# A change to a kernel

A Trainium2 kernel in Tile. Each change is traced through the code before it is run; then its result is given, and at the end why.

## The inputs

From the reference program:

~~~python
D_MODEL = 1024
BATCH = 1
SEQ = 512
DEPTH = 1
GRID_W = 64
D_MIX = 256
N_BRANCH = 4
EPS = 1e-6
HY_ORDER = 2
HY_SHORT = 3
HY_BANDS = 16
HY_EMB = 2 * HY_BANDS + 1
HY_FFN = 64
HY_TARGET = 1e-2
HY_FAST_DECAY = 0.3
HY_SLOW_DECAY = 1.5
FN_GROUPS = 4
MLA_HEADS = 4
MLA_NOPE = 64
MLA_ROPE = 32
MLA_V = 64
MLA_Q_RANK = 256
MLA_KV_RANK = 128
ROPE_THETA = 10000.0
Q_BLOCK = 128
NA_HEADS = 4
NA_HEAD_DIM = D_MIX // NA_HEADS
NA_WIN_R = 8
NA_WIN_C = 16
N_EXPERTS = 16
EC_CAPACITY_FACTOR = 2
D_FF_EXPERT = 1024
PLE_DIM = 256
HY_COLS = 3 * D_MIX
FN_COLS = D_MIX
NA_COLS = 3 * D_MIX
GATE_COLS = N_BRANCH * D_MODEL
IN_SIZES = (HY_COLS, FN_COLS, MLA_Q_RANK, MLA_KV_RANK, MLA_ROPE, NA_COLS, GATE_COLS)
IN_COLS = sum(IN_SIZES)
kernel_name = "hybrid_hyena_fnet_mla_natten_ec_moe_encoder"
~~~

The reference program's inputs, by name, type and shape:

~~~text
x: float32 [1, 512, 1024]
p: float32 [1, 1, 512, 256]
norm1_g: float32 [1, 1024]
w_in: float32 [1, 1024, 6304]
b_gate: float32 [1, 4096]
hy_conv_w: float32 [1, 3, 768]
hy_conv_b: float32 [1, 768]
hf_w1: float32 [1, 33, 64]
hf_b1: float32 [1, 64]
hf_freq: float32 [1, 2, 64]
hf_w2: float32 [1, 64, 64]
hf_b2: float32 [1, 64]
hf_w3: float32 [1, 64, 1024]
hy_skip: float32 [1, 2, 256]
q_norm_g: float32 [1, 256]
w_uq: float32 [1, 256, 384]
kv_norm_g: float32 [1, 128]
w_ukv: float32 [1, 128, 512]
rpb: float32 [1, 4, 15, 31]
w_br: float32 [1, 4, 256, 1024]
w_out: float32 [1, 1024, 1024]
norm2_g: float32 [1, 1024]
w_router: float32 [1, 1024, 16]
w_e_gate: float32 [1, 16, 1024, 1024]
w_e_up: float32 [1, 16, 1024, 1024]
w_e_down: float32 [1, 16, 1024, 1024]
norm3_g: float32 [1, 1024]
w_ple_gate: float32 [1, 1024, 1024]
w_ple_proj: float32 [1, 256, 1024]
final_g: float32 [1024]
~~~

## The kernel

This version passes the check below. Parts that the changes do not touch are left out, as marked.

~~~python
import math
from contextlib import ExitStack, contextmanager
import numpy as np
import concourse.bass as bass
from concourse import mybir
F32 = mybir.dt.float32
F32R = mybir.dt.float32r
I32 = mybir.dt.int32
U32 = mybir.dt.uint32
AF = mybir.ActivationFunctionType
ALU = mybir.AluOpType
AX = mybir.AxisListType
PSUM = bass.MemoryType.PSUM
DRAM = bass.MemoryType.DRAM
D = 1024
T = 512
R, C = 8, 64
NE, CAP = 16, 64
EPS = 1e-6
NEG = -1.0e30
TWO_PI_1 = 6.28125
TWO_PI_2 = float(np.float32(2 * math.pi - 6.28125))
TWO_PI_3 = float(np.float32(2 * math.pi - 6.28125 - float(np.float32(2 * math.pi - 6.28125))))
MAGIC = 12582912.0
PI_CLAMP = 3.1415925
TP = np.arange(T)
NAT = (TP % R) * C + TP // R
PAR = np.array([r * C + 2 * c2 + par for par in range(2) for c2 in range(32) for r in range(8)])
NW = 18
BIG = 10
HEAP = 26
MB = 11
EP = 9
NP = 14
LP = 100
FN = (2, 4)
XW = (0, 3)
SQP = (0, 2)
LB, LS, LC = 100, 0, 100
JOBS = {0: [("b", LB, 1), ("b", LB, 2)], 1: [("s", LS, 0), ("b", LB, 3)], 2: [("c", LC, 0)], 3: [("s", LS, 1)], 4: [("c", LC, 1)], 5: [("s", LS, 2)], 6: [("c", LC, 2)], 7: [("s", LS, 3)], 8: [("c", LC, 3)], 9: [("s", LS, 4)], 10: [("c", LC, 4)], 11: [("s", LS, 5)], 12: [("c", LC, 5)], 13: [("s", LS, 6)], }
KS = 4
SOLO = (14, 15)
TPOOL = 1
NB0 = 1
SM = {}
def _smalls_layout():
    off = 0
    for name, n in (("g1", 8), ("bg", 32), ("cw0", 6), ("cw1", 6), ("cw2", 6), ("cb", 6), ("sk", 4), ("qg", 2),
                    ("kg", 1), ("g3", 8), ("g2", 8), ("fr0", 1), ("fr1", 1), ("fb1", 1), ("fb2", 1)):
        SM[name] = (off, n)
        off += n
    return off
NSM = _smalls_layout()
def shape_constants():
# ... lines 55 to 78 left out
    c["c_rope"] = np.stack([np.tile(co, (4, 1)), np.tile(si, (4, 1))], axis=1)
    t01 = np.linspace(0.0, 1.0, T, dtype=f32)
    bands = np.linspace(1e-4, 15, 16, dtype=f32)
    za = ((f32(2.0 * math.pi) * np.arange(T, dtype=f32))[:, None] * bands).astype(f32) / f32(T)
    z = np.concatenate([t01[:, None], np.cos(za.astype(np.float64)), -np.sin(za.astype(np.float64))], axis=1)
    c["c_z"] = z[PAR].T
    mx, mn = math.log(1e-2) / 0.3, math.log(1e-2) / 1.5
    dl = np.abs(np.linspace(mn, mx, 256, dtype=f32))
    win = np.exp(-(t01[:, None] * dl).astype(np.float64))
    wb = win.copy()
    wb[0] = 0.0
    c["c_win"] = np.stack([win, wb], axis=1)[PAR].reshape(4, 128, 512).transpose(1, 0, 2)
    q = np.arange(128)
    cl, rq = q // 8, q % 8
    masks = []
    for typ, c0, k0, nk in ((0, 0, 0, 24), (1, 16, 8, 32), (2, 48, 40, 24)):
        cq = c0 + cl
        cs = np.clip(cq - 8, 0, 48)
        ck = k0 + np.arange(nk)
        ok = (ck[None, :] >= cs[:, None]) & (ck[None, :] < cs[:, None] + 16)
        masks.append(np.repeat(np.where(ok, 0.0, NEG), 8, axis=1))
    c["c_mask"] = np.concatenate(masks, axis=1)
    c["c_id"] = np.eye(128)
    c["c_rev"] = np.kron(np.eye(2), np.eye(64)[::-1])
    c["c_nat"] = np.tile(NAT[None, :], (128, 1))
    return {k: np.ascontiguousarray(v, dtype=np.float32) for k, v in c.items()}
def layouts(inp):
    a = {k: np.asarray(v) for k, v in inp.items()}
    x = a["x"][0]
    o = {"x": x}
    o["xT"] = x[NAT].T.reshape(8, 128, T).transpose(1, 0, 2)
    w = a["w_in"][0]
    cols = list(range(0, 768)) + list(range(768, 1024)) + list(range(1024, 1280)) + list(range(1280, 1408))
    pe = np.arange(1408, 1440)
    sw = np.concatenate([pe[16:], pe[:16]])
    cols += list(pe) + list(sw) + list(pe) + list(sw)
    cols += list(range(1440, 2208)) + list(range(2208, 6304))
    wt = w[:, cols].reshape(8, 128, 50, 128).transpose(2, 1, 0, 3).reshape(50, 128, 1024)
    o["w_in"] = wt
    o["w_br"] = a["w_br"][0].reshape(4, 2, 128, 8, 128).transpose(0, 3, 2, 1, 4).reshape(32, 128, 256)
    wuq = a["w_uq"][0].reshape(256, 4, 96)
    nope = wuq[:, :, :64].reshape(256, 256)
    pe = wuq[:, :, 64:]
    pes = np.concatenate([pe[:, :, 16:], pe[:, :, :16]], axis=2)
    wq = np.concatenate([nope, pe.reshape(256, 128), pes.reshape(256, 128)], axis=1)
    o["w_uq"] = wq.reshape(2, 128, 512).transpose(1, 0, 2)
    wkv = a["w_ukv"][0].reshape(128, 4, 128)
    o["w_ukv"] = np.concatenate([wkv[:, :, :64].reshape(128, 256), wkv[:, :, 64:].reshape(128, 256)], axis=1)
    rp = a["rpb"][0]
    pad = np.zeros((4, 15 * 31 + 128), np.float32)
    pad[:, 64:64 + 465] = rp.reshape(4, 465)
    q = np.arange(128)
    cl, rq = q // 8, q % 8
    m, rk = np.arange(32), np.arange(8)
    idx = 64 + (rk[None, None, :] - rq[:, None, None] + 7) * 31 + (m[None, :, None] + 7 - cl[:, None, None])
    o["rpb"] = pad[:, idx].transpose(1, 0, 2, 3).reshape(128, 4, 256)
    o["w_out"] = a["w_out"][0].reshape(4, 2, 128, 2, 512).transpose(3, 0, 2, 1, 4).reshape(8, 128, 1024)
    sm = np.zeros((128, NSM), np.float32)
    def put(name, v):
        off, n = SM[name]
        v = np.asarray(v).reshape(n, -1).T
        sm[:v.shape[0], off:off + n] = v
    put("g1", a["norm1_g"][0])
    put("bg", a["b_gate"][0])
    for i in range(3):
        put(f"cw{i}", a["hy_conv_w"][0, i])
    put("cb", a["hy_conv_b"][0])
    put("sk", a["hy_skip"][0])
    put("qg", a["q_norm_g"][0])
    put("kg", a["kv_norm_g"][0])
    put("g3", a["norm3_g"][0])
    put("g2", a["norm2_g"][0])
    put("fr0", a["hf_freq"][0, 0])
    put("fr1", a["hf_freq"][0, 1])
    put("fb1", a["hf_b1"][0])
    put("fb2", a["hf_b2"][0])
    o["sm"] = sm
    o["hf_w1"] = a["hf_w1"][0]
    o["hf_w2"] = a["hf_w2"][0]
    o["hf_w3"] = a["hf_w3"][0]
    o["g2b"] = a["norm2_g"]
    o["gfb"] = a["final_g"][None]
    o["p"] = a["p"][0, 0]
    o["w_router"] = a["w_router"][0].reshape(8, 128, 16).transpose(1, 0, 2)
    o["w_e_gate"] = a["w_e_gate"][0]
    o["w_e_up"] = a["w_e_up"][0]
    o["w_e_down"] = a["w_e_down"][0]
    o["w_ple_gate"] = a["w_ple_gate"][0].reshape(8, 128, 1024)
    o["w_ple_proj"] = a["w_ple_proj"][0].reshape(2, 128, 1024)
    o["pT"] = a["p"][0, 0][NAT].T.reshape(2, 128, T).transpose(1, 0, 2)
    o = {k: np.ascontiguousarray(v) for k, v in o.items()}
    o.update(shape_constants())
    return o
def body(tc, nc, A, out, dbg=None, stop=None):
    with ExitStack() as ctx:
        _body(ctx, tc, nc, A, out, dbg or {}, stop)
def _body(ctx, tc, nc, A, out, dbg, stop):
    act, dve, pool, pe, sp = nc.scalar, nc.vector, nc.gpsimd, nc.tensor, nc.sync
    def tap(name, ap, idx=None):
        if name in dbg:
            sp.dma_start(dbg[name] if idx is None else dbg[name][idx], ap)
    p0 = ctx.enter_context(tc.tile_pool(name="p0", bufs=1))
    dram = ctx.enter_context(tc.tile_pool(name="dram", bufs=1, space=DRAM))
    psum = ctx.enter_context(tc.tile_pool(name="psum", bufs=1, space=PSUM))
    NBANK = {"mm": 2, "pj": 1, "y": 1, "b": 2, "t": 2}
    def ps(tag):
        return psum.tile([128, 512], F32, name=f"ps_{tag}", tag=tag, bufs=NBANK[tag])
    sm = p0.tile([128, NSM], F32, name="sm")
    act.dma_start(sm, A["sm"])
    ident = p0.tile([128, 128], F32, name="ident")
    ones = p0.tile([128, 1], F32, name="ones")
    dve.memset(ones, 1.0)
    rfil = p0.tile([128, 4], F32, name="rfil")
    tiny = ctx.enter_context(tc.tile_pool(name="tiny", bufs=1))
    rbs = p0.tile([128, 512], F32, name="rbs")
    def S(name, i=0):
        o, n = SM[name]
        return sm[:, o + i:o + i + 1]
    hbg = p0.tile([128, 32], F32, name="hbg")
    dve.tensor_scalar(hbg, sm[:, SM["bg"][0]:SM["bg"][0] + 32], 0.5, None, op0=ALU.mult)
    def small(n, tag, dt=F32, bufs=8):
        return tiny.tile([128, 16], dt, name=tag, tag=tag, bufs=bufs)[:, :n]
    def rows(ap, b):
        return bass.AP(tensor=ap.tensor, offset=ap.offset + b * 16 * D, ap=[[D, 16], [C * D, 8], [1, D]])
    def rstd(v, scale, out=None, tag="r"):
        n = v.shape[1]
        ve = small(n, tag + "v", bufs=2)
        dve.tensor_scalar(ve, v, scale, EPS, op0=ALU.mult, op1=ALU.add)
        i = small(n, tag + "i", I32, bufs=2)
        dve.tensor_scalar(i, ve.bitcast(I32), 1, None, op0=ALU.arith_shift_right)
        dve.tensor_scalar(i, i, -1.0, 1597463007.0, op0=ALU.mult, op1=ALU.add)
        y = i.bitcast(F32)
        t = small(n, tag + "t", bufs=2)
        for it in range(3):
            dve.tensor_mul(t, y, y)
            dve.scalar_tensor_tensor(t, t, -0.5, ve, op0=ALU.mult, op1=ALU.mult)
            if it == 2:
                y2 = out if out is not None else small(n, tag + "o", bufs=2)
            else:
                y2 = y
            dve.scalar_tensor_tensor(y2, t, 1.5, y, op0=ALU.add, op1=ALU.mult)
            y = y2
        return y
    def row_bcast(r, tag="b"):
        p = ps(tag)
        for b in range(4):
            pe.matmul(p[:, b * 128:(b + 1) * 128], r[:, b:b + 1].to_broadcast([128, 128]), ident,
                      start=True, stop=True)
        return p
    ring = ctx.enter_context(tc.tile_pool(name="ring", bufs=6))
    mpool = ctx.enter_context(tc.tile_pool(name="mp", bufs=1))
    def MT(name, dt=F32):
        return mpool.tile([128, 512], dt, name=name, tag="m", bufs=MB)
    def YT(name, dt=F32R):
        return mpool.tile([128, 512], dt, name=name, tag="y", bufs=8)
    ctxL = ctx.enter_context(ExitStack())
    ctxR = ctx.enter_context(ExitStack())
    hpool = ctxL.enter_context(tc.tile_pool(name="hT", bufs=1))
    wsp = ctxL.enter_context(tc.tile_pool(name="wsplit", bufs=2))
    gp = ctxL.enter_context(tc.tile_pool(name="gp", bufs=1))
    rb = ctxL.enter_context(tc.tile_pool(name="rb", bufs=4))
    ctxB = ctxR.enter_context(ExitStack())
    pin = ctxB.enter_context(tc.tile_pool(name="pin", bufs=8, side="right"))
    heap = ctxB.enter_context(tc.tile_pool(name="heap", bufs=HEAP, side="right"))
    def H(name, dt=F32):
        return heap.tile([128, 512], dt, name=name, tag="h")
    def PIN(name):
        return pin.tile([128, 512], F32, name=name, tag="p")
    def U_():
        return gp.tile([128, 528], F32, name="U", tag="U", bufs=2)
    wq = {}
    def wload(key, src):
        t = ring.tile([128, 1024], F32, name="w", tag="w")
        sp.dma_start(t, src)
        wq[key] = t
    def wsplit(key):
        raw = wq.pop(key)
        hi = wsp.tile([128, 1024], F32R, name="whi", tag="whi")
        act.copy(hi, raw)
        lo = wsp.tile([128, 1024], F32R, name="wlo", tag="wlo")
        dve.tensor_sub(lo, raw, hi.bitcast(F32))
        return hi, lo
    def split(name, v, alloc=H, eng=dve):
        n, w = v.shape
        hi = (YT if name == "ht" else alloc)(name + "h", F32R)[0:n, 0:w]
        lo = (YT if name == "P" else MT if name == "M" else alloc)(name + "l", F32R)[0:n, 0:w]
        act.copy(hi, v)
        eng.tensor_sub(lo, v, hi.bitcast(F32))
        return hi, lo
    def mms(p, w, ws, m, ms, start, stop):
        mm3(p, w[0][:, ws], w[1][:, ws], m[0][:, ms], m[1][:, ms], start, stop)
    act.dma_start(ident, A["c_id"])
    zt = H("zt")
    act.dma_start(zt[0:33], A["c_z"])
    w1 = H("w1")
    act.dma_start(w1[0:33, 0:64], A["hf_w1"])
    act.dma_start(w1[0:64, 64:128], A["hf_w2"])
    hhi = [hpool.tile([128, 512], F32R, name=f"hhi{k}") for k in range(8)]
    hlo = [hpool.tile([128, 512], F32R, name=f"hlo{k}") for k in range(8)]
    xt_ = []
    for i in range(4):
        t = ring.tile([128, 1024], F32, name="w", tag="w")
        sp.dma_start(t.rearrange("p (k t) -> p k t", k=2), A["xT"][:, 2 * i:2 * i + 2])
        if i in XW:
            wload(XW.index(i), A["w_in"][XW.index(i)])
        xt_.append(t)
    w01 = []
    for k in range(8):
        x = xt_[k // 2][:, (k % 2) * 512:(k % 2 + 1) * 512]
        act.activation(hhi[k], x, AF.Copy, scale=S("g1", k))
        dve.scalar_tensor_tensor(hlo[k], x, S("g1", k), hhi[k].bitcast(F32), op0=ALU.mult, op1=ALU.subtract)
        if k == 1:
            w01.append(wsplit(0))
    w01.append(wsplit(1))
    sq = None
    for k in range(8):
        x = xt_[k // 2][:, (k % 2) * 512:(k % 2 + 1) * 512]
        s2 = H("sq")
        if k in SQP:
            pool.tensor_mul(s2, x, x)
        else:
            act.activation(s2, x, AF.Square)
        if sq is None:
            sq = s2
        else:
            dve.tensor_add(sq, sq, s2)
    w3 = [H("w3a"), H("w3b")]
    for o in range(2):
        sp.dma_start(w3[o][0:64], A["hf_w3"][:, o * 512:(o + 1) * 512])
    win = []
    for i in range(4):
        t = YT("win", F32)
        sp.dma_start(t, A["c_win"][:, i])
        win.append(t)
    wload(2, A["w_in"][2])
    ht = []
    for i in range(4):
        t = H("ht")
        sp.dma_start(t, A["c_ht"][i])
        ht.append(t)
    for m in range(3, 6):
        wload(m, A["w_in"][m])
    p = ps("t")
    for b in range(4):
        pe.matmul(p[:, b:b + 1], sq[:, b * 128:(b + 1) * 128], ones, start=True, stop=True)
    act.copy(rbs, row_bcast(rstd(p[:, 0:4], 1.0 / D)))
    def sin_layer(p, fr, fb):
        a = H("sa")[0:64]
        dve.tensor_scalar(a, p, S(fb)[0:64], S(fr)[0:64], op0=ALU.add, op1=ALU.mult)
        k = H("sk")[0:64]
        dve.tensor_scalar(k, a, 1.0 / (2 * math.pi), MAGIC, op0=ALU.mult, op1=ALU.add)
        dve.tensor_scalar(k, k, MAGIC, None, op0=ALU.subtract)
        for c in (TWO_PI_1, TWO_PI_2, TWO_PI_3):
            dve.scalar_tensor_tensor(a, k, -c, a, op0=ALU.mult, op1=ALU.add)
        dve.tensor_scalar(a, a, PI_CLAMP, -PI_CLAMP, op0=ALU.min, op1=ALU.max)
        act.activation(a, a, AF.Sin)
        return a
    def mm3(p, whi, wlo, mhi, mlo, start, stop):
        pe.matmul(p, whi, mhi, start=start, stop=False)
        pe.matmul(p, whi, mlo, start=False, stop=False)
        pe.matmul(p, wlo, mhi, start=False, stop=stop)
    def proj(whi, wlo):
        p = ps("mm")
        for k in range(8):
            s = slice(k * 128, (k + 1) * 128)
            mm3(p, whi[:, s], wlo[:, s], hhi[k], hlo[k], k == 0, k == 7)
        return p
    def proj_in(m, dst, view=None):
        p = proj(*(w01[m] if m < 2 else wsplit(m)))
        if view is None:
            dve.tensor_mul(dst, p, rbs)
        else:
            dve.tensor_mul(view(dst), p.rearrange("p (c a r) -> p a c r", a=2, r=8),
                           rbs.rearrange("p (c a r) -> p a c r", a=2, r=8))
    UC = []
    for m in range(6):
        U = U_()
        dve.memset(U[:, 0:1], 0.0)
        dve.memset(U[:, 527:528], 0.0)
        proj_in(m, U[:, 8:520])
        dve.tensor_copy(U[:, 1:8], U[:, 512:519])
        dve.tensor_copy(U[:, 520:527], U[:, 9:16])
        t1 = H("c1")
        act.activation(t1, U[:, 8:520], AF.Identity, bias=S("cb", m), scale=S("cw1", m))
        dve.scalar_tensor_tensor(t1, U[:, 0:512], S("cw0", m), t1, op0=ALU.mult, op1=ALU.add)
        uc = H("uc")
        ov = uc.rearrange("p (a c r) -> p a c r", a=2, r=8)
        u2 = U[:, 16:528].rearrange("p (c a r) -> p a c r", a=2, r=8)
        t2 = t1.rearrange("p (c a r) -> p a c r", a=2, r=8)
        for par in range(2):
            dve.scalar_tensor_tensor(ov[:, par], u2[:, par], S("cw2", m), t2[:, par], op0=ALU.mult, op1=ALU.add)
        tap("uc", uc, m)
        UC.append(uc)
        if m == FN[0]:
            p = ps("b")
            pe.matmul(p[0:64], w1[0:33, 0:64], zt[0:33], start=True, stop=True)
            h1 = sin_layer(p[0:64], "fr0", "fb1")
        if m == FN[1]:
            p = ps("b")
            pe.matmul(p[0:64], w1[0:64, 64:128], h1, start=True, stop=True)
            h2 = sin_layer(p[0:64], "fr1", "fb2")
    ht = [split("ht", t) for t in ht]
    Pt, Mt = [], []
    prs = ps("t")
    for i in range(4):
        fb = []
        for o in range(2):
            p = ps("b")
            pe.matmul(p, h2[:, i * 128:(i + 1) * 128], w3[o][0:64], start=True, stop=True)
            f = H("fb")
            dve.tensor_mul(f, p, win[i])
            fb.append(f)
        P_, M_, Q_ = H("P"), H("M"), H("Q")
        for o in range(2):
            s = slice(o * 256, (o + 1) * 256)
            dve.tensor_add(P_[:, s], fb[o][:, 0:256], fb[o][:, 256:512])
            dve.tensor_sub(M_[:, s], fb[o][:, 0:256], fb[o][:, 256:512])
            act.activation(fb[o], fb[o], AF.Square)
            pool.tensor_add(Q_[:, s], fb[o][:, 0:256], fb[o][:, 256:512])
        Pt.append(split("P", P_, eng=dve))
        Mt.append(split("M", M_, eng=dve))
        for j in range(4):
            pe.matmul(prs[:, i * 4 + j:i * 4 + j + 1], Q_[:, j * 128:(j + 1) * 128], ones, start=True, stop=True)
    q4 = small(16, "q4", bufs=1)
    act.copy(q4, prs[:, 0:16])
    rq = small(4, "rq", bufs=1)
    dve.tensor_reduce(rq, q4.rearrange("p (i j) -> p j i", i=4), axis=AX.X, op=ALU.add)
    rstd(rq, 1.0, out=rfil)
    tap("rfil", rfil)
    KR, KI = [], []
    for fc in range(2):
        fs = slice(fc * 128, (fc + 1) * 128)
        fi = slice(256 + fc * 128, 256 + (fc + 1) * 128)
        for src, sl, dst in ((Pt, fs, KR), (Mt, fi, KI)):
            pr = []
            for par in (1, 0):
                p = ps("b")
                for j in range(2):
                    mms(p, ht[par * 2 + j], sl, src[par * 2 + j], slice(0, 512), j == 0, j == 1)
                if par:
                    od = H("od")
                    act.copy(od, p)
            kk = [MT("K0"), MT("K1")]
            dve.tensor_add(kk[0], p, od)
            dve.tensor_sub(kk[1], p, od)
            dst.append(kk)
    if stop == "filter":
        return
    hi_t = []
    for fc in range(2):
        r = []
        for tab in range(2):
            t = H("hi")
            sp.dma_start(t, A["c_hi"][fc, :, tab])
            r.append(t)
        hi_t.append(r)
    def long_conv(z, o):
        zt = []
        for par in range(2):
            p = ps("t")
            for j in range(2):
                for c in range(2):
                    pe.transpose(p[:, j * 256 + c * 128:j * 256 + (c + 1) * 128],
                                 z[c][:, par * 256 + j * 128:par * 256 + (j + 1) * 128], ident)
            zt.append(split("zt", p))
        Aq, Wq = [], []
        for fc in range(2):
            zz = []
            for tab in range(2):
                sl = slice(tab * 256 + fc * 128, tab * 256 + (fc + 1) * 128)
                p = ps("b")
                for par in range(2):
                    for j in range(2):
                        mms(p[:, par * 256:(par + 1) * 256], ht[par * 2 + j], sl, zt[par],
                            slice(j * 256, (j + 1) * 256), j == 0, j == 1)
                od = H("od")
                act.copy(od[:, 0:256], p[:, 256:512])
                q = H("ZZ")
                dve.tensor_add(q[:, 0:256], p[:, 0:256], od[:, 0:256])
                dve.tensor_sub(q[:, 256:512], p[:, 0:256], od[:, 0:256])
                zz.append(q)
            zr, zi = zz
            s = slice(o * 256, (o + 1) * 256)
            y, m1 = H("yy"), H("m1")
            for h in range(2):
                hs = slice(h * 256, (h + 1) * 256)
                kr, ki = KR[fc][h][:, s], KI[fc][h][:, s]
                dve.tensor_mul(y[:, hs], zr[:, hs], kr)
                dve.tensor_mul(m1[:, hs], zi[:, hs], ki)
                dve.tensor_mul(zr[:, hs], zr[:, hs], ki)
                dve.tensor_mul(zi[:, hs], zi[:, hs], kr)
            dve.tensor_sub(y, y, m1)
            dve.tensor_add(zr, zr, zi)
            a_, w_ = H("AA"), H("WW")
            for t, v in ((a_, y), (w_, zr)):
                dve.tensor_add(t[:, 0:256], v[:, 0:256], v[:, 256:512])
                dve.tensor_sub(t[:, 256:512], v[:, 0:256], v[:, 256:512])
            Aq.append(a_)
            Wq.append(w_)
        res = []
        for c in range(2):
            p = ps("b")
            for par in range(2):
                n = 0
                for fc in range(2):
                    for tab, src in ((0, Aq), (1, Wq)):
                        pe.matmul(p[:, par * 256:(par + 1) * 256],
                                  src[fc][:, par * 256 + c * 128:par * 256 + (c + 1) * 128],
                                  hi_t[fc][tab][:, par * 256:(par + 1) * 256], start=n == 0, stop=n == 3)
                        n += 1
            t = H("cv")
            act.activation(t, p, AF.Identity, bias=0.0, scale=rfil[:, o * 2 + c:o * 2 + c + 1])
            dve.scalar_tensor_tensor(t, z[c], S("sk", o * 2 + c), t, op0=ALU.mult, op1=ALU.add)
            res.append(t)
        return res
    Y = {}
    @contextmanager
    def later(n):
        c = tc.cur_priority
        tc.cur_priority = c + n
        yield
        if not n:
            return
        tc.cur_priority = c
    def put_y(n, c, t):
        if "y" in dbg:
            t2 = H("ytap")
            act.copy(t2, t)
            tap("y", t2, n * 2 + c)
        hi = YT("yh")
        act.copy(hi, t)
        lo = YT("yl")
        dve.tensor_sub(lo, t, hi.bitcast(F32))
        Y[n, c] = hi, lo
    z = UC[4:6]
    cv = long_conv(z, 0)
    z = []
    for c in range(2):
        t = H("z1")
        dve.tensor_mul(t, cv[c], UC[c])
        z.append(t)
    cv = long_conv(z, 1)
    for c in range(2):
        t = H("yt")
        dve.tensor_mul(t.rearrange("p (c a r) -> p a c r", a=2, r=8),
                       cv[c].rearrange("p (a c r) -> p a c r", a=2, r=8),
                       UC[2 + c].rearrange("p (a c r) -> p a c r", a=2, r=8))
        put_y(0, c, t)
    M = [MT(f"M{d}") for d in range(8)]
    first = [True] * 8
    def gates(n):
        wbr = []
        for d in range(8):
            wload(("g", n, d), A["w_in"][18 + n * 8 + d])
            t = rb.tile([128, 256], F32, name="wb", tag="wb")
            sp.dma_start(t, A["w_br"][n * 8 + d])
            wbr.append(t)
        for d in range(8):
            bh = rb.tile([128, 256], F32R, name="bh", tag="bh", bufs=2)
            act.copy(bh, wbr[d])
            bl = rb.tile([128, 256], F32R, name="bl", tag="bl", bufs=2)
            dve.tensor_sub(bl, wbr[d], bh.bitcast(F32))
            p = proj(*wsplit(("g", n, d)))
            g = gp.tile([128, 512], F32, name="sg", tag="sg", bufs=3)
            dve.tensor_mul(g, p, rbs)
            act.activation(g, g, AF.Tanh, bias=hbg[:, n * 8 + d:n * 8 + d + 1], scale=0.5)
            q = ps("pj")
            for c in range(2):
                s = slice(c * 128, (c + 1) * 128)
                mm3(q, bh[:, s], bl[:, s], Y[n, c][0], Y[n, c][1], c == 0, c == 1)
            if first[d]:
                dve.scalar_tensor_tensor(M[d], g, 1.0, q, op0=ALU.add, op1=ALU.mult)
                first[d] = False
            else:
                dve.scalar_tensor_tensor(g, g, 1.0, q, op0=ALU.add, op1=ALU.mult)
                dve.tensor_add(M[d], M[d], g)
    if stop == "hyena":
        return
    for m in range(12, 18):
        wload(m, A["w_in"][m])
    rpb = [H("rpb0"), H("rpb1")]
    for i in range(2):
        sp.dma_start(rpb[i].rearrange("p (h m) -> p h m", h=2), A["rpb"][:, 2 * i:2 * i + 2])
    mk = [H("mk0"), H("mk1")]
    sp.dma_start(mk[0][:, 0:448], A["c_mask"][:, 0:448])
    sp.dma_start(mk[1][:, 0:192], A["c_mask"][:, 448:640])
    BM = {}
    for typ, (m0, nk, mt, mo) in enumerate(((64, 192, 0, 0), (0, 256, 0, 192), (0, 192, 1, 0))):
        for pair in range(2):
            t = H("BM")
            for hh in range(2):
                pool.tensor_add(t[:, hh * nk:(hh + 1) * nk], rpb[pair][:, hh * 256 + m0:hh * 256 + m0 + nk],
                                mk[mt][:, mo:mo + nk])
            BM[typ, pair] = t
    na = []
    for i in range(6):
        t = PIN("na")
        proj_in(12 + i, t)
        na.append(t)
    vch = []
    p = ps("t")
    vt = H("vch")
    for c in range(2):
        pe.transpose(p[:, c * 128:(c + 1) * 128], na[4 + c][:, 0:128], ident)
        pe.transpose(p[:, 256 + c * 128:256 + (c + 1) * 128], na[4 + c][:, 384:512], ident)
    act.copy(vt[0:64, 0:256], p[0:64, 0:256])
    act.copy(vt[64:128, 0:256], p[64:128, 256:512])
    vch.append(vt[:, 0:256])
    for i in range(1, 4):
        p = ps("t")
        vt = H("vch")
        for c in range(2):
            pe.transpose(p[:, c * 128:(c + 1) * 128], na[4 + c][:, 128 * i - 64:128 * i + 64], ident)
        act.copy(vt[:, 0:256], p[:, 0:256])
        vch.append(vt[:, 0:256])
    KB = ((0, 24, 0), (8, 32, 1), (24, 32, 1), (40, 24, 2))
    PIECES = (((0, 64, 0, 0), (64, 192, 1, 0)), ((0, 128, 1, 0), (128, 256, 2, 0)),
              ((0, 128, 2, 0), (128, 256, 3, 0)), ((0, 128, 3, 0), (128, 192, 0, 64)))
    for pair in range(2):
        py = ps("y")
        for b in range(4):
            k0, nkc, typ = KB[b]
            nk = nkc * 8
            if b % 2 == 0:
                pb = [ps("b"), ps("b")]
                for bb in (b, b + 1):
                    kk0, kn = KB[bb][0] * 8, KB[bb][1] * 8
                    for hh in range(2):
                        hs = slice(hh * 64, (hh + 1) * 64)
                        pe.matmul(pb[hh][:, (bb % 2) * 256:(bb % 2) * 256 + kn],
                                  na[pair][hs, bb * 128:(bb + 1) * 128],
                                  na[2 + pair][hs, kk0:kk0 + kn], start=True, stop=True)
            s = H("s")
            sv = s[:, 0:2 * nk].rearrange("p (h k) -> p h k", h=2)
# ... lines 613 to 650 left out
    for k in range(2):
        t = H("wuq")
        sp.dma_start(t, A["w_uq"][:, k])
        wuq.append(split("wuq", t))
    wukv = H("wukv")
    sp.dma_start(wukv, A["w_ukv"])
    wukv = split("wukv", wukv)
    cs_, sq_ = [], []
    for i in range(3):
# ... lines 660 to 666 left out
    for b in range(4):
        s = slice(b * 128, (b + 1) * 128)
        pe.matmul(p[:, b:b + 1], sq_[0][:, s], ones, start=True, stop=False)
        pe.matmul(p[:, b:b + 1], sq_[1][:, s], ones, start=False, stop=True)
        pe.matmul(p[:, 4 + b:5 + b], sq_[2][:, s], ones, start=True, stop=True)
    rq_ = rstd(p[:, 0:4], 1.0 / 256, tag="q")
    rk_ = rstd(p[:, 4:8], 1.0 / 128, tag="k")
    cn = []
    pq = row_bcast(rq_)
    for i in range(2):
        t = H("cn")
        dve.scalar_tensor_tensor(t, cs_[i], S("qg", i), pq, op0=ALU.mult, op1=ALU.mult)
        cn.append(split("cn", t))
    pk = row_bcast(rk_)
    t = H("cn")
    dve.scalar_tensor_tensor(t, cs_[2], S("kg"), pk, op0=ALU.mult, op1=ALU.mult)
    cn.append(split("cn", t))
    every = slice(0, 512)
    p = PIN("kpe")
# ... lines 686 to 695 left out
    for m in range(4):
        p = ps("b")
        for k in range(2):
            mms(p, wuq[k], slice(m * 128, (m + 1) * 128), cn[k], every, k == 0, k == 1)
        if m < 2:
            act.copy(qT[2 * m][0:64], p[0:64])
            act.copy(qT[2 * m + 1][0:64], p[64:128])
        else:
            t = H("qpe")
            dve.tensor_mul(t, p, rope[m - 2])
# ... lines 706 to 709 left out
    for m in range(2):
        p = ps("b")
        mms(p, wukv, slice(m * 128, (m + 1) * 128), cn[2], every, True, True)
        act.copy(kT[2 * m][0:64], p[0:64])
        act.copy(kT[2 * m + 1][0:64], p[64:128])
    V = [H("V0"), H("V1")]
    for i in range(2):
        p = ps("b")
        for j in range(2):
            b = 2 * i + j
            mms(p[:, j * 256:(j + 1) * 256], cn[2], slice(b * 128, (b + 1) * 128), wukv, slice(256, 512), True, True)
        act.copy(V[i], p)
    sc = 96.0 ** -0.5
    for pair in range(2):
        PT = {}
        for hh in range(2):
            h = 2 * pair + hh
            q_, k_ = split("qT", qT[h][0:96], eng=dve), split("kT", kT[h][0:96], eng=dve)
            Pq = []
            for b in range(4):
                p = ps("b")
                mms(p, q_, slice(b * 128, (b + 1) * 128), k_, slice(0, 512), True, True)
                mx = small(1, "mmx", bufs=4)
                dve.reduce_max(mx, p, axis=AX.X)
# ... lines 734 to 762 left out
    for i in range(4):
        t = H("ft")
        sp.dma_start(t, A["c_ft"][i])
        ft.append(split("ft", t))
    c64 = H("c64")
    sp.dma_start(c64[:, 0:256], A["c_c64"])
# ... lines 769 to 773 left out
    uk = []
    for par in range(2):
        p = ps("t")
        for j in range(2):
            for c in range(2):
                pe.transpose(p[:, j * 256 + c * 128:j * 256 + (c + 1) * 128],
                             ut[c][:, par * 256 + j * 128:par * 256 + (j + 1) * 128], ident)
        uk.append(split("uk", p))
    for c in range(2):
        e = [H("eC"), H("eS")]
        for par in range(2):
            p = ps("b")
            for j in range(2):
                mms(p, uk[par], slice(j * 256 + c * 128, j * 256 + (c + 1) * 128), ft[par * 2 + j], slice(0, 512),
                    j == 0, j == 1)
            act.copy(e[0][:, par * 256:(par + 1) * 256], p[:, 0:256])
            act.copy(e[1][:, par * 256:(par + 1) * 256], p[:, 256:512])
        p = ps("b")
        pe.matmul(p, c64[:, 0:128], e[0], start=True, stop=False)
        pe.matmul(p, c64[:, 128:256], e[1], start=False, stop=True)
        xo = H("xo")
        act.copy(xo[:, 0:256], p[:, 256:512])
# ... lines 796 to 803 left out
    xr = ctx.enter_context(tc.tile_pool(name="xr", bufs=1, side="right", reuse_waits="tile"))
    X = [xr.tile([128, D], F32, name=f"X{b}") for b in range(4)]
    nat = xr.tile([128, T], F32, name="nat")
    ia = xr.tile([128, 32], F32, name="ia")
    iap = xr.tile([128, 8], F32, name="iap")
    ii = xr.tile([128, 16], I32, name="ii")
    wr = xr.tile([128, 8, 16], F32, name="wr")
    wo = ctxR.enter_context(tc.tile_pool(name="wo", bufs=8, side="right", reuse_waits="tile"))
    def load_out(half):
        r_ = []
        for kp in range(4):
            wload("o", A["w_out"][half * 4 + kp])
            raw = wq.pop("o")
            for kk in range(2):
                r = raw[:, kk * 512:(kk + 1) * 512]
                hi = wo.tile([128, 512], F32R, name="woh", tag="woh")
                act.copy(hi, r)
                lo = wo.tile([128, 512], F32R, name="wol", tag="wol")
                dve.tensor_sub(lo, r, hi.bitcast(F32))
                r_.append((hi, lo))
        return r_
    gates(2)
# ... lines 826 to 832 left out
    xl = ctx.enter_context(tc.tile_pool(name="xl", bufs=1, reuse_waits="tile"))
    def XH(name, dt=F32):
        return xl.tile([128, 512], dt, name=name, tag="x", bufs=8)
    xT = [[XH("xT"), XH("xT")] for b in range(4)]
    xe = xl.tile([128, D], F32, name="xe")
    grow = xl.tile([128, D], F32, name="grow")
    same = xl.tile([128, 64], F32, name="same")
    one = xl.tile([128, 128], F32, name="one")
    e6 = [xl.tile([128, 64], F32, name=f"e6{i}") for i in range(2)]
    WG = [xl.tile([128, D], F32, name=f"WG{k}") for k in range(8)]
    zp = ctx.enter_context(tc.tile_pool(name="zp", bufs=5, reuse_waits="tile"))
    h2d = dram.tile([T, D], F32, name="h2d")
    ppd = dram.tile([T, D], F32, name="ppd")
    def ZT(name):
        return zp.tile([128, D], F32, name=name, tag="z")
    pT = ZT("pT")
    wpp = [ZT("wpp") for k in range(2)]
    def bcast_row(t, ap):
        act.dma_start(t, bass.AP(tensor=ap.tensor, offset=ap.offset, ap=[[0, 128], [1, D]]))
    MG = []
    for d in range(8):
        hi = YT(f"Mh{d}")
        act.activation(hi, M[d], AF.Copy, scale=0.5)
        lo = MT("Ml", F32R)
        dve.scalar_tensor_tensor(lo, M[d], 0.5, hi.bitcast(F32), op0=ALU.mult, op1=ALU.subtract)
        MG.append((hi, lo))
    wout.append(load_out(1))
    act.dma_start(wr, A["w_router"])
# ... lines 861 to 868 left out
    lgw = [xl.tile([128, 64], F32, name=f"lgw{i}") for i in range(2)]
# ... lines 870 to 875 left out
    def sumsq(t, acc, junk):
        act.activation(junk, t, AF.Square, accum_out=acc)
    def half_row(ap, b, h):
        r = rows(ap, b)
        return bass.AP(tensor=r.tensor, offset=r.offset + h * 512, ap=[*r.ap[:-1], [1, 512]])
    def project(b):
        for h in range(2):
            q = ps(("pj", "y")[h])
            for k in range(2):
                pe.matmul(q, pT[:, k * 512 + b * 128:k * 512 + (b + 1) * 128],
                          wpp[k][:, h * 512:(h + 1) * 512], start=k == 0, stop=k == 1)
            st = MT("st")
            act.activation(st, q, AF.Copy, scale=0.5)
            sp.dma_start(half_row(ppd[:], b, h), st)
# ... lines 890 to 892 left out
            p = ps("mm")
# ... lines 894 to 933 left out
    big = ctx.enter_context(tc.tile_pool(name="big", bufs=BIG, side="right", reuse_waits="tile"))
# ... lines 935 to 960 left out
    pv = p[:, 0:32].rearrange("p (a e) -> p a e", a=2)
    pe.matmul(pv, one, tv[:, :, 1, :], start=True, stop=True)
    m = xe[:, 704:720]
    dve.tensor_tensor(m, tv[:, 1, 0], pv[:, 1], op=ALU.is_ge)
# ... lines 965 to 969 left out
    dve.tensor_copy(ii, ia[:, 0:16])
    for par in range(2):
        r = slice(par * 64, (par + 1) * 64)
        dve.tensor_copy(iap[r], ia[r, 0:16].rearrange("p (a b) -> p a b", b=2)[:, :, par])
    tap("ia", ia)
    for b in range(4):
        h2 = ZT("h2")
        dve.scalar_tensor_tensor(h2, X[b], r2[:, b:b + 1], grow, op0=ALU.mult, op1=ALU.mult)
        act.dma_start(rows(h2d[:], b), h2)
    Z = [ZT(f"Z{b}") for b in range(2)]
    dst = [small(1, f"dst{i}", bufs=1) for i in range(2)]
# ... lines 981 to 985 left out
    for k in range(8):
        sp.dma_start(WG[k], A["w_ple_gate"][k])
        act.activation(WG[k], WG[k], AF.Copy, scale=S("g3", k))
    def parts(hi, lo, v, eng=dve):
        act.copy(hi, v)
        eng.tensor_sub(lo, v, hi.bitcast(F32))
    def xparts(b):
        r_ = []
        for i in range(2):
            r_.append((MT("xTh", F32R), YT("xTl")))
            parts(*r_[i], xT[b][i], pool)
        return r_
    nsplit = 0
    def gsplit(k, h, eng=dve):
        nonlocal nsplit
        hi, lo = gh_[nsplit % 2], gl_[nsplit % 2]
        nsplit += 1
        parts(hi, lo, WG[k][:, h * 512:(h + 1) * 512], eng)
        return hi, lo
    def base(i):
        bp, h = divmod(i, 2)
        p = [ps("b"), ps("b")]
        for k in range(8):
            gh, gl = gsplit(k, h, pool)
            for j in range(2):
                hi, lo = xps[2 * bp + j][k // 4]
                t = slice((k % 4) * 128, (k % 4 + 1) * 128)
                mm3(p[j], hi[:, t], lo[:, t], gh, gl, k == 0, k == 7)
        for j in range(2):
            act.copy(Z[2 * bp + j][:, h * 512:(h + 1) * 512], p[j])
# ... lines 1016 to 1027 left out
    def wtile(src):
        nonlocal n_w
        n_w += 1
        if n_w % (BIG + 6) < 6:
            t = ring.tile([128, 1024], F32, name="w", tag="w")
        else:
            t = big.tile([128, 1024], F32, name="w2", tag="w2")
        if src is not None:
            sp.dma_start(t, src)
        return t
    ys = [MT("ys"), MT("ys")]
    sg = XH("sg")
    hd = XH("hd").rearrange("p (a b c) -> p a b c", a=4, b=2)
    xts = [XH("xt").rearrange("p (a b) -> p a b", a=8) for i in range(2)]
    rowsT = []
    def fetch(e):
        r = slice((e % 2) * 64, (e % 2 + 1) * 64)
        g = pool.indirect_dma_start(out=xe[r], out_offset=None, in_=h2d[:],
                                in_offset=bass.IndirectOffsetOnAxis(ap=ii[0:64, e:e + 1], axis=0))
        p = ps("t")
        for k in range(8):
            pe.transpose(p[:, k * 64:(k + 1) * 64], xe[r, k * 128:(k + 1) * 128], ident[r, r])
        act.copy(xts[e % 2].rearrange("p a b -> p (a b)"), p)
        return g
# ... lines 1052 to 1059 left out
        g, u = ps("mm"), ps("mm")
# ... lines 1061 to 1068 left out
    def paired(y, lt, w, k0=0, k1=8):
        for k in range(k0, k1):
            for h in range(2):
                pe.matmul(y[h * 64:(h + 1) * 64], lt[:, k % 4, k // 4, :], w[k][:, h * 512:(h + 1) * 512],
                          start=k == 0, stop=k == 7)
    def down(e, wd):
# ... lines 1075 to 1083 left out
        for h in range(2):
            hs = slice(h * 64, (h + 1) * 64)
            act.activation(ys[h][r], y[hs], AF.Copy, scale=ia[hs, 16 + e:17 + e])
    def scatter(s_, hi, lo, add):
        for b in range(4):
            for h in range(2):
                p = ps("b")
                t = s_[:, b * 128:(b + 1) * 128]
                pe.matmul(p, t, hi[h], start=True, stop=False)
                pe.matmul(p, t, lo[h], start=False, stop=True)
                s = slice(h * 512, (h + 1) * 512)
                dve.tensor_add(add[b][:, s], add[b][:, s], p)
    def spread(j):
        sel = MT("sel", F32R)
        dve.tensor_scalar(sel, nat, iap[:, j:j + 1], None, op0=ALU.is_equal)
        yh, yl = [[MT("yh", F32R) for h in range(2)] for i in range(2)]
        yTh, yTl = [[YT("yT") for h in range(2)] for i in range(2)]
        for h in range(2):
            parts(yh[h], yl[h], ys[h])
# ... lines 1103 to 1108 left out
    def correct():
        sel, yTh, yTl = rowsT.pop(0)
        ch, cl = [[MT("ch", F32R) for h in range(2)] for i in range(2)]
        for h in range(2):
            c = ps("pj")
            for k in range(8):
                gh, gl = gsplit(k, h)
                t = slice((k % 4) * 128, (k % 4 + 1) * 128)
                mm3(c, yTh[k // 4][:, t], yTl[k // 4][:, t], gh, gl, k == 0, k == 7)
            parts(ch[h], cl[h], c)
        scatter(sel, ch, cl, Z)
    def embed():
# ... lines 1121 to 1131 left out
        for i, e in enumerate(SOLO):
            v = p[:, i * 64:(i + 1) * 64]
            pe.matmul(v, ia[0:64, e:e + 1].to_broadcast([64, 128]), ident[0:64, 0:64], start=True, stop=True)
            dve.tensor_scalar(e6[i], v, iap[:, 6:7], None, op0=ALU.is_equal)
        dve.tensor_scalar(same, p[:, 64:128], ia[:, 14:15], None, op0=ALU.is_equal)
# ... lines 1137 to 1152 left out
    def spread_rows(m, y, t):
        q = ps("b")
        for h in range(2):
            pe.matmul(q[h * 64:(h + 1) * 64], m[h], y[h], start=True, stop=True)
        dve.tensor_add(t, t, q)
    def row_rstd(v, tag, junk):
        a = small(1, tag + "a", bufs=2)
        sumsq(v, a, junk)
        q = ps("t")
        pe.matmul(q[:, 0:1], one, a, start=True, stop=True)
        return rstd(q[:, 0:1], 1.0 / D, tag=tag)
    def finish_start(x_, xgT, junk):
        p = ps("t")
        for k in range(4):
            pe.transpose(p[:, k * 128:(k + 1) * 128], x_[:, k * 128:(k + 1) * 128], ident)
        act.copy(xgT, p)
        r = row_rstd(x_, "u", junk)
        dve.tensor_scalar(r, r, 0.5, None, op0=ALU.mult)
        return r
    def finish_gate(c, xgT, k0, k1):
        paired(c, xgT.rearrange("p (a b c) -> p a b c", a=4, b=2), WG, k0, k1)
    def finish_end(i, x_, c, r, zg, junk):
        act.activation(zg, c, AF.Tanh, scale=r)
        dve.scalar_tensor_tensor(zg, zg, 1.0, ppg[i], op0=ALU.add, op1=ALU.mult)
        dve.tensor_add(x_, x_, zg)
        r = row_rstd(x_, "w", junk)
        dve.scalar_tensor_tensor(x_, x_, r, fin, op0=ALU.mult, op1=ALU.mult)
    fetch(0)
    for e in range(NP):
        wd = up(e)
        g = fetch(e + 1)
        if e == NP - 1:
            xg = [MT("xg") for i in range(2)]
            gather()
        down(e, wd)
# ... lines 1188 to 1190 left out
        if e == EP:
            pp = [[YT("PP", F32) for i in range(2)] for b in range(2)] + [
                [t[:, 0:512], t[:, 512:1024]] for t in (grow, pp3)]
            ppg = [rbs, MT("ppg")]
            with tc.issue_after(g.ins):
                embed()
# ... lines 1197 to 1201 left out
    correct()
    fin = YT("fin", F32)
    for h in range(2):
        hs = slice(h * 64, (h + 1) * 64)
        act.dma_start(fin[hs], bass.AP(tensor=A["gfb"].tensor, offset=A["gfb"].offset + h * 512, ap=[[0, 64], [1, 512]]))
    gfb = [YT("gfb", F32) for h in range(2)]
    for h in range(2):
        act.dma_start(gfb[h], bass.AP(tensor=A["gfb"].tensor, offset=A["gfb"].offset + h * 512, ap=[[0, 128], [1, 512]]))
# ... lines 1210 to 1218 left out
    finish_gate(c14, xgT, KS, 8)
    xgT2, zg2 = MT("xgT"), MT("zg")
    dve.scalar_tensor_tensor(xg[1], y, ia[:, 31:32], xg[1], op0=ALU.mult, op1=ALU.add)
    r15 = finish_start(xg[1], xgT2, zg2)
    c15 = ps("mm")
# ... lines 1224 to 1256 left out
_OUT = "out_0_dram"
def kernel(**inputs):
# ... lines 1259 to 1263 left out
    for name, v in layouts(inputs).items():
        key = f"in_{name}_dram"
        arrays[key] = v
        aps[name] = nc.dram_tensor(key, v.shape, mybir.dt.from_np(v.dtype), kind="ExternalInput").ap()
    out = nc.dram_tensor(_OUT, (T, D), F32, kind="ExternalOutput").ap()
# ... lines 1269 to 1273 left out
~~~

## The check

Each version is built for the chip and then run in the instruction-level simulator with its race detector on. The run must end, and the outputs must be finite and agree with the reference within bounds. A version can fail by a data race, a semaphore race, a deadlock, NaN or inf, wrong values, a read of memory that it has not written, or a refusal by the build. The simulator fills memory that was never written with NaN and refuses most reads of bytes that still belong to an earlier tile. Tile gives a tile its slot at its first write; tiles of one tag take their slots in the order in which the code first writes them, while other ready work may be reordered; a deadlock over slots is found when the kernel is built.

## Change 1, to the kernel above

~~~diff
--- before.py
+++ after.py
@@ -261,7 +261,7 @@
     def split(name, v, alloc=H, eng=dve):
         n, w = v.shape
         hi = (YT if name == "ht" else alloc)(name + "h", F32R)[0:n, 0:w]
-        lo = (YT if name == "P" else MT if name == "M" else alloc)(name + "l", F32R)[0:n, 0:w]
+        lo = alloc(name + "l", F32R)[0:n, 0:w]
         act.copy(hi, v)
         eng.tensor_sub(lo, v, hi.bitcast(F32))
         return hi, lo
@@ -376,15 +376,16 @@
         if m == FN[1]:
             p = ps("b")
             pe.matmul(p[0:64], w1[0:64, 64:128], h1, start=True, stop=True)
-            h2 = sin_layer(p[0:64], "fr1", "fb2")
-    ht = [split("ht", t) for t in ht]
+            h2 = split("h2", sin_layer(p[0:64], "fr1", "fb2"))
+            w3 = [split("w3", w3[o][0:64]) for o in range(2)]
+    ht = [(*split("ht", t), t) for t in ht]
     Pt, Mt = [], []
     prs = ps("t")
     for i in range(4):
         fb = []
         for o in range(2):
             p = ps("b")
-            pe.matmul(p, h2[:, i * 128:(i + 1) * 128], w3[o][0:64], start=True, stop=True)
+            mms(p, h2, slice(i * 128, (i + 1) * 128), w3[o], slice(0, 512), True, True)
             f = H("fb")
             dve.tensor_mul(f, p, win[i])
             fb.append(f)
@@ -395,8 +396,8 @@
             dve.tensor_sub(M_[:, s], fb[o][:, 0:256], fb[o][:, 256:512])
             act.activation(fb[o], fb[o], AF.Square)
             pool.tensor_add(Q_[:, s], fb[o][:, 0:256], fb[o][:, 256:512])
-        Pt.append(split("P", P_, eng=dve))
-        Mt.append(split("M", M_, eng=dve))
+        Pt.append(P_)
+        Mt.append(M_)
         for j in range(4):
             pe.matmul(prs[:, i * 4 + j:i * 4 + j + 1], Q_[:, j * 128:(j + 1) * 128], ones, start=True, stop=True)
     q4 = small(16, "q4", bufs=1)
@@ -414,7 +415,7 @@
             for par in (1, 0):
                 p = ps("b")
                 for j in range(2):
-                    mms(p, ht[par * 2 + j], sl, src[par * 2 + j], slice(0, 512), j == 0, j == 1)
+                    pe.matmul(p, ht[par * 2 + j][2][:, sl], src[par * 2 + j], start=j == 0, stop=j == 1)
                 if par:
                     od = H("od")
                     act.copy(od, p)
~~~

### Trace

1. The diff, hunk by hunk.
   - `split`: `lo` now always comes from `alloc` (default `H`, pool `heap`, tag "h", 26 slots). Only names "P" and "M" went elsewhere before (`YT`, `MT`).
   - Filter MLP end: `h2` becomes a pair (`h2h`, `h2l`), and `w3` becomes two pairs, all in tag "h". `ht` becomes four triples (hi, lo, raw).
   - Filter matmul: one fp32 matmul becomes `mms(p, h2, ..., w3[o], slice(0, 512), True, True)` into a "b" bank.
   - `Pt` and `Mt` hold the raw `P_`, `M_` instead of split pairs.
   - KR/KI matmuls: `mms` becomes a single fp32 `pe.matmul` with `ht[...][2][:, sl]` and raw `src`.

2. Names and shapes of the new pairs. `sin_layer` returns `a`, which is `H("sa")[0:64]`, shape [64, 512]. `split` takes `n, w = 64, 512` and slices both new tiles to that. `act.copy(hi, v)` and `eng.tensor_sub(lo, v, hi.bitcast(F32))` write all 64 rows before use. `w3[o][0:64]` was loaded in full by `sp.dma_start(w3[o][0:64], ...)`. The comprehension reads the old `w3` list and rebinds the name once, at m == FN[1] == 4. Nothing unwritten is read here.

3. Does the new matmul have legal operands? For i = 0, `w[0][:, 0:128]` is [64, 128] and `m[0][:, 0:512]` is [64, 512], giving K = 64 and output [128, 512] fp32, one 2 KiB bank. The three matmuls of `mm3` run start=True, then two without start, with stop on the last. The bank belongs to this group alone. The Trainium skill's PSUM page says the first clears the written bits and the later ones accumulate, so the sum is hi·hi + hi·lo + lo·hi. `mm3` is defined before the first call. The partitions start at 0 for both operands. Sound.

4. The KR/KI matmul. With par = 1, j = 0, fc = 0: `ht[2][2]` is the raw fp32 tile loaded from `c_ht`, sliced 0:128, and `src[2]` is `P_` with 512 columns. Both are F32 with K = 128, and start/stop cover j = 0 and j = 1. The value is the same product taken in fp32. `long_conv` calls `mms(..., ht[...], ...)`, which indexes [0] and [1] only, so the third member does no harm. Values hold.

5. Tags "y" and "m". "y" holds 4 `win` and 4 `hth`, exactly 8; no `Pl` follows now, so the first four `yh`/`yl` wait only for `win` to retire. "m" loses four `Ml` tiles, leaving 8 K tiles of 11. Both ease.

6. Tag "h" grows in lifetimes: the raw `ht` stay live, and the pairs double `h2` and `w3`. Does the tag still fit in 26 slots at each first write? Count the tiles with a later reader as the m loop ends:
   - UC: 6. UC[4:6] are `z`, UC[0:2] multiply `cv` later, UC[2:4] make `yt`.
   - raw `ht`: 4, read in the KR/KI loop.
   - `h2h`, `h2l`: 2, read by the filter matmuls up to i = 3.
   - `w3` pairs: 4, read up to i = 3.

   That is 16. `zt`, `w1`, `sq`, `h1`, `sa`, `sk`, `c1` and the raw `w3a`, `w3b` have had their last readers. At m = 4 itself the occupancy is UC 5, ht 4, the filter inputs and six new tiles, about 18, which fits.

7. `ht = [(*split("ht", t), t) for t in ht]`: hi goes to "y", lo goes to `H`. Four `htl` join, and each raw tile is retained. The total is 20 tiles that stay beyond the whole i loop or to its end.

8. The i loop, first trip. `fb` for o = 0 and 1: 22. `P_`: 23, `M_`: 24, both written by the dve ops. `Q_` is first written by `pool.tensor_add(Q_[:, s], fb[o]...)`: 25. This fits. After the trip, `fb` (both) and `Q_` retire, `Q_` after the four `prs` matmuls. `P_` and `M_` stay because `Pt.append(P_)`, `Mt.append(M_)` keep them for KR/KI. Standing count: 22.

9. Second trip, i = 1. `fb[0]`: 23, `fb[1]`: 24. `P_`: 25, `M_`: 26. All 26 slots are taken. `Q_` then needs a 27th. Which of the 26 could leave first?
   - `fb[0]`, `fb[1]`: `Q_` is computed from them (`fb[o][:, 0:256]`, `fb[o][:, 256:512]`), so they cannot retire before `Q_` has a slot.
   - `P_`, `M_` of trips 0 and 1: their readers are the KR/KI matmuls, after the loop, whose `od` tile is a later first write of the same tag.
   - `h2` and `w3` pairs: read by the matmuls of i = 2 and 3, whose results go to `fb` tiles first written after `Q_`. The two-bank tag "b" also holds those matmuls back, since its banks are emptied by the `fb` writes.
   - raw `ht` and `htl`: readers in KR/KI and `long_conv`, later still.
   - UC: readers after `long_conv`, except that UC[4:6] are transposed at its head and also read at `dve.scalar_tensor_tensor(t, z[c], ...)` into `cv`, again an "h" tile later in order.

   None of the 26 can be freed without `Q_`. The circle is closed.

10. Could the scheduler reorder around it? Tiles of one tag receive their slots in code order of first write, and `Q_` follows `P_` and `M_` within the trip. Reordering other ready work frees nothing, since every holder waits on something behind `Q_`.

11. A check of the counting against the version before. Standing before its i loop: UC 6, `htl` 4, `h2` 1, `w3` 2 = 13. At i = 3, `Ph` and `Mh` from three trips add 6, then `fb` 2 and `P_`, `M_`, `Q_` 3 give 24, and the high parts of this trip bring it to 26 at most. The same method gives a fit there, so its count is consistent with HEAP = 26. The change raises the standing count by 7 (4 raw `ht`, 1 for `h2`, 2 for `w3`), while each trip still keeps two tiles.

12. Remaining places, briefly. Pool and dve operands of the new lines are all SBUF, with no GpSimd access to PSUM. The tags keep their sizes, so SBUF space does not grow. The left-out lines of `shape_constants` supply `c_ht` unchanged, and the other left-out parts come after the filter section and cannot free a slot for `Q_`.

13. Weighing. No value, race or operand fault stands. The one finding is certain on every schedule: at i = 1 the first write of `Q_` asks tag "h" for a 27th live tile with 26 slots, and every holder waits on work behind it. It should be reported as a slot deadlock when the kernel is built, before any run.

Verdict before the run: it deadlocks (chance of passing: 3 in 100).

### Result

The version deadlocked.

~~~text
DeadlockException: Deadlock detected!
Tile bh_1642 (needed by I-1643, InstTensorCopy from kernel.py::539) is waiting for a slot of tag 'bh' (without tag= or offset=, a tile's tag is its name) of pool 'rb' (bufs=2); all of that tag's slots are held by bh_1554, bh_1598.
Tile wb_1548 (needed by I-1549, InstDMACopy from kernel.py::535) is waiting for a slot of tag 'wb' (without tag= or offset=, a tile's tag is its name) of pool 'rb' (bufs=4); all of that tag's slots are held by wb_1532, wb_1536, wb_1540, wb_1544.
Tile ps_t_718 (needed by I-719, InstMatmult from kernel.py::442) is waiting for a slot of tag 't' of pool 'psum' (bufs=2); all of that tag's slots are held by ps_t_525, ps_t_709.
Tile ps_b_607 (needed by I-608, InstMatmult from kernel.py::337) is waiting for a slot of tag 'b' of pool 'psum' (bufs=2); all of that tag's slots are held by ps_b_580, ps_b_586.
Tile Q_567 (needed by I-571, InstTensorTensor from kernel.py::398) is waiting for a slot of tag 'h' of pool 'heap' (bufs=26); all of that tag's slots are held by M_539, M_566, P_538, P_565, fb_557, fb_563, h2h_456, h2l_457, ht_194, ht_196, ht_198, ht_200, htl_510, htl_514, htl_518, htl_522, uc_269, uc_306, uc_347, uc_400, uc_441, uc_506, w3h_460, w3h_464, w3l_461, w3l_465.
Tile sg_1719 (needed by I-1720, InstTensorTensor from kernel.py::544) is waiting for a slot of tag 'sg' (without tag= or offset=, a tile's tag is its name) of pool 'gp' (bufs=3); all of that tag's slots are held by sg_1587, sg_1631, sg_1675.
Tile ps_mm_1782 (needed by I-1783, InstMatmult from kernel.py::337) is waiting for a slot of tag 'mm' of pool 'psum' (bufs=2); all of that tag's slots are held by ps_mm_1694, ps_mm_1738.
Tile whi_1866 (needed by I-1867, InstTensorCopy from kernel.py::257) is waiting for a slot of tag 'whi' (without tag= or offset=, a tile's tag is its name) of pool 'wsplit' (bufs=2); all of that tag's slots are held by whi_1778, whi_1822.
[cut]
~~~

## Trying a fix

Step 9 found it: `Q_567` is the second trip's `Q_`, and the 26 holders of tag 'h' are its 20 standing tiles, two `fb` and two trips' `P_`/`M_`. Moving only `P_` or only `M_` leaves 27 at `i == 3`; both must leave the heap.

~~~diff
--- before.py
+++ after.py
@@ -390,5 +390,5 @@
             dve.tensor_mul(f, p, win[i])
             fb.append(f)
-        P_, M_, Q_ = H("P"), H("M"), H("Q")
+        P_, M_, Q_ = YT("P", F32), MT("M"), H("Q")
         for o in range(2):
             s = slice(o * 256, (o + 1) * 256)
~~~

The heap now needs 20 standing tiles plus two `fb` and `Q_`, 23 of 26. In tag "y", each `P_` can take the slot of `win[i]`, whose readers come before it. In tag "m", four `M_` and eight K tiles make 12 for 11 slots, but the last K tile is written after the last matmuls that read `M_`. These are the places the old `Pl` and `Ml` used. A second fault hidden later in the build remains a small risk. Chance of passing: 92 in 100.

The patched version passed the check.

The run confirms that the slots now suffice and the values, those of the fp32 KR/KI products included, hold, though not on a chip. The patch cures the fault and keeps the whole change. Its slot waits add no order that the data did not ask for: each `P_` waits for a `win` slot whose last readers write the `fb` tiles that it adds, and the last K tile waits for an `M_` that its own matmuls read. "leaves 27 at `i == 3`; both must" is false: one alone gives 26 at i = 2 and 21 at i = 3.

## Why change 1 failed

The rule comes from the stated check: tiles of one tag take slots in code order of first write, so a first write must not need a slot whose holders all wait on work behind it.

Before the change, the split of `ht` let the raw tiles retire, and each split of `P_` or `M_` kept one "h" tile, its low part going to `YT` or `MT`.

On a chip. The build stops while the instructions are being ordered, so no program exists and nothing reaches a chip.

The trace in hindsight. The forecast was right, with the cause. Step 9 decided it: its 26 holders are those in the message, tile for tile.

Step 11 is false in "3 give 24": at i = 3 both `fb` tiles are written, so `h2` and the two `w3` tiles have had their last read. The true count is 10 + 6 + 2 + 3 = 21, or 23 with the high parts.

Step 9 is false for i = 2 in one side remark, that tag "b" "also holds those matmuls back"; for i = 3 it holds. `P_565` and `M_566` have their slots, so the `fb` writes of i = 1 have emptied that trip's banks. `ps_b_580` and `ps_b_586`, numbered after `Q_567`, are the banks of i = 2, and `ps_b_607`, of i = 3, is the one shown waiting. For the `h2` and `w3` pairs the circle stands on i = 3 alone.

The deadlock bears out step 10: reordering did not free a slot. The arithmetic of steps 3 and 4 was run in the patched version, which passed.

To carry over. When a change adds tiles to a fixed-slot tag or keeps its tiles live for longer, count the live tiles at each first write of every loop trip, and strike off a tile only if its last reader waits neither on that first write nor on one behind it in the tag.
